# A change to a kernel

A Trainium2 kernel in Tile. Each change is traced through the code before it is run; then its result is given, and at the end why.

## The inputs

From the reference program:

~~~python
D_MODEL = 1024
BATCH = 1
SEQ = 1024
DEPTH = 1
GRID_W = 64
CTX_LEN = 256
EPS = 1e-6
RET_HEADS = 4
RET_QK_DIM = 128
RET_V_DIM = 256
RET_QK_WIDTH = RET_HEADS * RET_QK_DIM
RET_V_WIDTH = RET_HEADS * RET_V_DIM
RET_CHUNK = 128
ROPE_BASE = 10000.0
HY_WIDTH = 512
HY_SHORT = 3
HY_POS_DIM = 33
HY_BANDS = (HY_POS_DIM - 1) // 2
HY_FFN = 64
HY_DECAY_TARGET = 1e-2
HY_FAST_PCT = 0.3
HY_SLOW_PCT = 1.5
N_GROUPS = 4
EXPERTS_PER_GROUP = 8
N_EXPERTS = N_GROUPS * EXPERTS_PER_GROUP
TOP_K = 2
EXPERT_HIDDEN = 512
MOE_BLOCK = 128
IN_WIDTH = 2 * RET_QK_WIDTH + 2 * RET_V_WIDTH + 3 * HY_WIDTH + 2 * D_MODEL
IN_SPLITS = (RET_QK_WIDTH, 2 * RET_QK_WIDTH, 2 * RET_QK_WIDTH + RET_V_WIDTH, 2 * RET_QK_WIDTH + 2 * RET_V_WIDTH, 2 * RET_QK_WIDTH + 2 * RET_V_WIDTH + 3 * HY_WIDTH, 2 * RET_QK_WIDTH + 2 * RET_V_WIDTH + 3 * HY_WIDTH + D_MODEL)
MLA_HEADS = 8
QK_NOPE = 64
QK_ROPE = 32
V_DIM = 64
Q_LORA = 384
KV_LORA = 256
Q_BLOCK = 128
MLA_OUT = MLA_HEADS * V_DIM
def setup_inputs(seed=0):
    out = dict(first_inputs(seed))
    for name, value in second_inputs(seed + 1).items():
        if name != "x":
            out[name + "_2"] = value
    return out
def setup_inputs(seed=0):
    import zlib
    import numpy as np
    out = dict(_drawn_inputs(seed))
    spreads = {}
    factors = {'hy_conv_b': 4.084,
     'hy_ffn_b1': 6.079,
     'hy_ffn_freq': 5.954,
     'hy_ffn_b2': 4.314,
     'router_group_b': 4.868,
     'router_expert_b': 4.748,
     'q_norm_g_2': 8.0,
     'kv_norm_g_2': 4.656,
     'k_k_2': 39.064,
     'k_a_2': 3.049,
     'lnx_g_2': 20.345,
     'lnx_b_2': 44.181,
     'gate_b_2': 6.03,
     'router_group_b_2': 12.191,
     'router_expert_b_2': 16.449,
     'norm_final_g_2': 7.869,
     'norm_ffn_g_2': 5.235}
    for name, (base, spread) in spreads.items():
        noise = np.random.default_rng([zlib.crc32(name.encode()), seed]).standard_normal(out[name].shape)
        drawn = base * np.exp(spread * noise) if base else spread * noise
        out[name] = jnp.asarray(drawn.astype(out[name].dtype))
    for name, factor in factors.items():
        out[name] = (out[name] * factor).astype(out[name].dtype)
    return out
~~~

## The kernel

This version passes the check below. Parts that the changes do not touch are left out, as marked.

~~~python
import math
from contextlib import ExitStack
import numpy as np
import concourse.bass as bass
import concourse.tile as tile
from concourse import mybir
from concourse.masks import make_identity
F32 = mybir.dt.float32
F32R = mybir.dt.float32r
BF = mybir.dt.bfloat16
I32 = mybir.dt.int32
U32 = mybir.dt.uint32
AF = mybir.ActivationFunctionType
OP = mybir.AluOpType
PSUM = bass.MemoryType.PSUM
DRAM = bass.MemoryType.DRAM
P = 128
S = 1024
D = 1024
# ... lines 20 to 23 left out
def dram(t, offset, ap):
    return bass.AP(tensor=t.tensor, offset=t.offset + offset, ap=ap)
class Kern:
    def __init__(self, ctx, tc, I, out, dbg=None):
        self.ctx, self.tc, self.nc, self.I, self.out, self.dbg = ctx, tc, tc.nc, I, out, dbg or {}
        nc = self.nc
        self.const = ctx.enter_context(tc.tile_pool(name="const", bufs=1))
        self.dr = ctx.enter_context(tc.tile_pool(name="dr", bufs=1, space=DRAM))
        self.ident = self.const.tile([P, P], F32, name="ident")
# ... lines 33 to 49 left out
    def load_w(self, pool, parts, kt, raw_bufs=2, bufs=12, half=4, eng=None, tag="", lazy=False, width=512, rpool=None, gain=None):
# ... lines 51 to 62 left out
        def one(i, r):
# ... lines 64 to 115 left out
    def ada_part(self, pool, psum, part, name, bufs=4):
        nc, I = self.nc, self.I
        aw = I["ada_w"][0]
        ps = psum.tile([P, 512], F32, name="pada", tag="pt")
        bias = pool.tile([P, 512], F32, name="ada_bias", bufs=1)
        for r in range(4):
            nc.gpsimd.dma_start(bias[32 * r:32 * r + 2], dram(I["ada_b"], part * 2048 + r * 512, [[0, 2], [1, 512]]))
# ... lines 123 to 133 left out
        for r in range(4):
            nc.vector.tensor_tensor(a[32 * r:32 * r + 2], ps[32 * r:32 * r + 2], bias[32 * r:32 * r + 2], OP.add)
        return a
    def rows_T(self, pool, psum, row, ntile, A, B, hi, lo, name):
# ... lines 138 to 142 left out
        for m in range(ntile):
# ... lines 144 to 147 left out
            if m % g == g - 1:
# ... lines 149 to 152 left out
                for k in range(KT):
                    pt = psum.tile([P, 512], F32, name="ptr", tag="pt")
                    for i in range(g):
                        nc.tensor.transpose(pt[:, i * P:(i + 1) * P], xs[m0 + i][:, k * P:(k + 1) * P], self.ident)
                    sl = slice(m0 * P, (m + 1) * P)
                    t = pool.tile([P, 512], F32, name="tT", bufs=2)
                    nc.scalar.activation(t[:, :g * P], pt[:, :g * P], AF.Identity, scale=A[:, k:k + 1], bias=B[:, k:k + 1])
                    self.split(t[:, :g * P], hi[:, k, sl], lo[:, k, sl], hi_eng=nc.vector,
                               lo_eng=nc.gpsimd if k % 2 else None)
    def loaded_rows(self, pool, src, bufs=6, tag="xrow"):
# ... lines 163 to 167 left out
    def mix1_in(self, exz):
# ... lines 169 to 185 left out
        with tc.tile_pool(name="a1", bufs=2) as pool, tc.tile_pool(name="a1t", bufs=2, space=PSUM) as pst, \
# ... lines 187 to 193 left out
            def features(rp, order, one):
                for b0 in range(0, len(order), 4):
                    fs = order[b0:b0 + 4]
                    parts, i = [], 0
                    while i < 4:
                        n = 1
                        while i + n < 4 and fs[i + n] == fs[i] + n:
# ... lines 201 to 204 left out
                    for j, f in enumerate(fs):
                        js = slice(j * P, (j + 1) * P)
                        dst = one(f)
                        for t2 in range(2):
                            ps = psm.tile([P, 512], F32, name="ps")
                            sl = slice(t2 * 512, (t2 + 1) * 512)
# ... lines 211 to 214 left out
            def gate(f):
                bcol = col["g_b"][:, f:f + 1] if f < 8 else col["bT"][:, f - 8:f - 7]
                to = self.gT[f * P:(f + 1) * P] if f < 8 else self.gates[(f - 20) * P:(f - 19) * P]
                def put(ps, sl):
                    t = t512()
                    nc.scalar.activation(t, ps, AF.Silu if f < 8 else AF.Sigmoid, bias=bcol)
                    nc.gpsimd.dma_start(to[:, sl], t)
                return put
            with tc.tile_pool(name="a1r", bufs=2, side="right") as rp, tc.tile_pool(name="fl", bufs=1, side="right") as fp, \
                    tc.tile_pool(name="flm", bufs=2, space=PSUM) as psf:
                with tc.tile_pool(name="a1x", bufs=2) as xp:
# ... lines 226 to 233 left out
                    for j in range(4):
                        nc.tensor.transpose(pt[:, j * P:(j + 1) * P], a0[:, j * P:(j + 1) * P], self.ident)
# ... lines 236 to 247 left out
            with tc.tile_pool(name="a1v", bufs=2) as rp:
                with tc.tile_pool(name="ad", bufs=1, side="right") as adp, \
                        tc.tile_pool(name="adm", bufs=1, space=PSUM) as adm:
                    with tc.tile_pool(name="a1q", bufs=2, side="right") as qp:
# ... lines 252 to 259 left out
                zp = exz.enter_context(tc.tile_pool(name="hyz", bufs=2, side="right"))
# ... lines 261 to 263 left out
                with tc.tile_pool(name="a1h", bufs=2) as hp:
                    x1f, vf = range(12, 16), range(16, 20)
                    x1 = [None]
                    def hy(f):
# ... lines 268 to 271 left out
                        def put(ps, sl):
                            nc.scalar.activation(ut[:, 1 + sl.start:1 + sl.stop], ps, AF.Identity,
                                                 bias=col["bT"][:, c:c + 1])
# ... lines 275 to 287 left out
                            if f in vf:
# ... lines 289 to 291 left out
                                for par in range(2):
                                    pt = pst.tile([P, 512], F32, name="ptz", tag="pt")
                                    for st in range(4):
                                        nc.tensor.transpose(pt[:, st * P:(st + 1) * P],
                                                            acc[:, 256 * st + par:256 * (st + 1):2], self.ident)
# ... lines 297 to 308 left out
    def qkv(self, wp, rp, qp, pst, psm, AB, hh, hl, t512):
# ... lines 310 to 312 left out
        for blk in (2, 3, 0, 1):
# ... lines 314 to 317 left out
            if blk == 2:
                ch = qp.tile([P, KT, CTX], F32R, name="ch", bufs=1)
                cl = qp.tile([P, KT, CTX], F32R, name="cl", bufs=1)
                with tc.tile_pool(name="a1c", bufs=2, side="right") as xp:
# ... lines 322 to 324 left out
            nc.gpsimd.dma_start(bb, dram(b_in, blk * 512, [[0, P], [1, 512]]))
            for m in range(NT + (2 if blk else 0)):
                H, L, mm_ = (hh, hl, m) if m < NT else (ch, cl, m - NT)
                sl = slice(mm_ * P, (mm_ + 1) * P)
                ps = psm.tile([P, 512], F32, name="ps")
# ... lines 330 to 341 left out
                cosb = rope[:, m, 0, None, :].to_broadcast([P, 4, P])
# ... lines 343 to 347 left out
                for s_ in range(2):
                    for a_ in range(2):
                        nc.gpsimd.tensor_tensor(uv[:, :, a_, s_], tv[:, :, a_, 1 - s_],
                                                sn[:, a_, None, s_].to_broadcast([P, 4, 32]), OP.mult)
# ... lines 352 to 355 left out
                for hd in range(4):
                    nc.tensor.transpose(pt[:, hd * P:(hd + 1) * P], r[:, hd * P:(hd + 1) * P], self.ident)
                rT = t512()
                nc.scalar.activation(rT, pt, AF.Copy)
# ... lines 360 to 366 left out
        nc.vector.tensor_scalar(x, ps, freq, fb, op0=OP.mult, op1=OP.add)
# ... lines 368 to 379 left out
    def filters(self, outer, psm):
        nc, tc, I = self.nc, self.tc, self.I
        filt = outer.tile([P, 8, 1024], F32, name="filt", bufs=1)
        with tc.tile_pool(name="fg", bufs=2, side="right") as pool:
            one = lambda shape, name: pool.tile(shape, F32, name=name, bufs=1)
            w1, w2, w3 = one([33, 64], "fw1"), one([64, 64], "fw2"), one([64, 1024], "fw3")
            cols = one([64, 8], "fcols")
            feats = one([33, S], "feats")
            nc.gpsimd.dma_start(feats, I["k_feats"])
            nc.gpsimd.dma_start(w1, I["hy_ffn_w1"][0])
            for i, n in enumerate(("hy_ffn_freq", "hy_ffn_b1", "hy_ffn_b2")):
                nc.gpsimd.dma_start(cols[:, i:i + 1], dram(I[n], 0, [[1, 64], [1, 1]]))
            nc.gpsimd.dma_start(w2, I["hy_ffn_w2"][0])
            nc.gpsimd.dma_start(w3, I["hy_ffn_w3"][0])
            tcol, delta = one([P, 8], "tcol"), one([P, 512], "delta")
            nc.gpsimd.dma_start(tcol, I["k_tcol"])
            nc.gpsimd.dma_start(delta, dram(I["k_delta"], 0, [[0, P], [1, 512]]))
            for i in (1, 2):
                nc.vector.tensor_tensor(cols[:, 2 + i:3 + i], cols[:, i:i + 1], cols[:, 0:1], OP.mult)
            hid = [one([64, S], f"hid{i}") for i in range(2)]
            for i in range(2):
                for t2 in range(2):
                    sl = slice(t2 * 512, (t2 + 1) * 512)
                    ps = psm.tile([P, 512], F32, name="ps")
                    nc.tensor.matmul(ps[:64], lhsT=(w1, w2)[i], rhs=(feats, hid[0])[i][:, sl], start=True, stop=True)
                    self.sin_of(pool, hid[i][:, sl], ps[:64], cols[:, 0:1], cols[:, 3 + i:4 + i], 64)
            ones = one([P, P], "ones")
            nc.gpsimd.memset(ones, 1.0)
            l1 = [psm.tile([P, 512], F32, name="l1") for d in range(2)]
            for i in range(8):
                dec = pool.tile([P, 512], F32, name="dec")
                nc.scalar.activation(dec, delta, AF.Exp, scale=tcol[:, i:i + 1])
                for d in range(2):
                    dl = slice(d * 512, (d + 1) * 512)
                    ps = psm.tile([P, 512], F32, name="ps")
# ... lines 415 to 419 left out
            inv = one([P, 1024], "inv")
            for d in range(2):
                nc.vector.reciprocal(inv[:, d * 512:(d + 1) * 512], l1[d])
# ... lines 423 to 425 left out
    def filters_f(self, filt, psm):
        nc, tc, I = self.nc, self.tc, self.I
        self.Hf = self.scratch("Hf", [4, 512, 512])
        with tc.tile_pool(name="ff", bufs=2, side="right") as pool:
            one = lambda shape, name: pool.tile(shape, F32, name=name, bufs=1)
            for c in range(2):
                E = one([P, 4, 512], "Eev")
                for par in range(2):
                    w = self.load_w(pool, [I["k_dft"][par * 2 + c]], 4, raw_bufs=3, bufs=2, half=1, tag="f", lazy=True)
                    acc = [psm.tile([P, 512], F32, name=("ps", "l1")[f % 2]) for f in range(4)]
# ... lines 436 to 446 left out
                    for f in range(4):
                        if par == 0:
                            nc.scalar.activation(E[:, f], acc[f], AF.Copy, scale=1.0 / 1024)
# ... lines 450 to 455 left out
    def hyena(self, zp, zh, zl, raws, exz, exm):
# ... lines 457 to 460 left out
        with tc.tile_pool(name="hyd", bufs=1) as pool, tc.tile_pool(name="hyp", bufs=1) as pp, tc.tile_pool(name="hym", bufs=8, space=PSUM) as psm:
            mats = {}
            psum = lambda: psm.tile([P, 512], F32, name="ps")
# ... lines 464 to 473 left out
            with tc.tile_pool(name="hye", bufs=1) as ep:
                T = lambda: ep.tile([P, 512], F32, name="hyt512", bufs=7)
                for fg in ((0, 1), (2,), (3,)):
# ... lines 477 to 486 left out
                    for f in fg:
# ... lines 488 to 493 left out
                        for c in range(2):
                            e = T()
                            nc.scalar.activation(e, EO[f][c], AF.Copy)
# ... lines 497 to 521 left out
            self.wr = exm.enter_context(tc.tile_pool(name="wr", bufs=2, side="right"))
            op_ = exo.enter_context(tc.tile_pool(name="hyo", bufs=2, side="right"))
# ... lines 524 to 536 left out
            for c in range(4):
                nc.scalar.activation(y1[:, c], ps1[c], AF.Copy)
# ... lines 539 to 555 left out
    def log_sigmoid(self, pool, out, x, n):
        nc = self.nc
        T = lambda nm: pool.tile([P, n], F32, name=nm, bufs=1)
        y, d, s2, p = T("ls_y"), T("ls_d"), T("ls_s2"), T("ls_p")
        nc.scalar.activation(y, x, AF.Abs)
        nc.scalar.activation(y, y, AF.Exp, scale=-1.0)
        nc.vector.tensor_scalar(d, y, 2.0, None, op0=OP.add)
        nc.vector.reciprocal(d, d)
# ... lines 564 to 572 left out
    def decays(self, cp, tp):
        nc, I = self.nc, self.I
        ks = 128.0 ** -0.5
        T = lambda shape, name, dt=F32: tp.tile(shape, dt, name=name)
        dl, lg = T([P, 8], "dl"), T([P, 8], "lg")
        nc.gpsimd.dma_start(dl, dram(I["ret_decay_logit"], 0, [[0, P], [1, 8]]))
# ... lines 579 to 599 left out
        nc.scalar.activation(gc, lg, AF.Exp, scale=128.0)
        Dm = cp.tile([P, 4, P], F32, name="Dm")
        dq = cp.tile([P, 8, P], F32, name="dq")
        for h in range(4):
            nc.vector.tensor_scalar(Dm[:, h], dpos, lg[:, h:h + 1], None, op0=OP.mult)
            nc.vector.scalar_tensor_tensor(Dm[:, h], dneg, lg[:, 4 + h:5 + h], Dm[:, h], op0=OP.mult, op1=OP.add)
            nc.scalar.activation(dq[:, h], rowf, AF.Exp, scale=lg[:, h:h + 1])
            nc.scalar.activation(dq[:, 4 + h], rowb, AF.Exp, scale=lg[:, 4 + h:5 + h])
# ... lines 608 to 610 left out
    def retention(self, pst):
# ... lines 612 to 614 left out
        with tc.tile_pool(name="rtc", bufs=1, side="right") as cp:
            with tc.tile_pool(name="rts", bufs=1, side="right") as tp:
                dk, gc, dq, Dm = self.decays(cp, tp)
            with tc.tile_pool(name="rt", bufs=1, side="right") as pool, \
                    tc.tile_pool(name="rtm", bufs=1, space=PSUM) as psm:
                for h in range(4):
# ... lines 621 to 631 left out
                    def decayed(d, k):
                        kd = pool.tile([P, 4, P], F32, name="kd", bufs=2)[:, :k.shape[1]]
                        nc.scalar.activation(kd, k, AF.Copy, scale=dk[:, 4 * d + h:4 * d + h + 1])
# ... lines 635 to 659 left out
                    for c0 in range(0, NC, 4):
                        qd = pool.tile([P, 2, 4, P], F32, name="qd")
                        for d in range(2):
                            nc.gpsimd.tensor_tensor(qd[:, d], qT[:, c0 * P:(c0 + 4) * P].rearrange("p (c i) -> p c i", c=4),
                                                    dq[:, 4 * d + h, None, :].to_broadcast([P, 4, P]), OP.mult)
# ... lines 665 to 669 left out
                        nc.vector.tensor_tensor(A, pa, Dm[:, h, None, :].to_broadcast([P, 4, P]), OP.mult)
# ... lines 671 to 681 left out
                    for t2 in range(2):
                        cs, sl = slice(4 * t2, 4 * t2 + 4), slice(t2 * 512, (t2 + 1) * 512)
                        nc.gpsimd.tensor_tensor(o[:, cs], o[:, cs], ss[:, 1, cs, None].to_broadcast([P, 4, 256]), OP.mult)
                        for v in range(2):
# ... lines 686 to 689 left out
                            for c in range(4):
                                nc.tensor.transpose(pt[:, c * P:(c + 1) * P], o[:, 4 * t2 + c, v * P:(v + 1) * P], self.ident)
                            nc.vector.tensor_tensor(g, g, pt, OP.mult)
                            nc.gpsimd.dma_start(self.rgT[f * P:(f + 1) * P, sl], g)
    def merge(self, wp, rpool, psm, gates, projs, mixed, tanh=False, order=(0, 1), bufs=12, late=False):
        nc = self.nc
        for b0 in range(0, KT, 4):
            ws = []
            def acts(k0, H, L, src, t2):
                if b0 == 0 and src is not None:
                    sl = slice(t2 * 512, (t2 + 1) * 512)
# ... lines 701 to 721 left out
            for t2 in range(2):
                sl = slice(t2 * 512, (t2 + 1) * 512)
# ... lines 724 to 726 left out
                        ps = psm.tile([P, 512], F32, name="ps")
# ... lines 728 to 739 left out
    def mix1(self, exp):
        nc, tc, I = self.nc, self.tc, self.I
        wr = self.wr
        with tc.tile_pool(name="mx", bufs=1, side="right") as mp:
            mixed = mp.tile([P, KT, S], F32, name="mixed")
            with tc.tile_pool(name="mw", bufs=2) as wp, tc.tile_pool(name="mwm", bufs=8, space=PSUM) as psm, \
                    tc.tile_pool(name="mg", bufs=1) as gp, tc.tile_pool(name="mh", bufs=1) as hp:
                hl = [[p.tile([P, kt, S], F32R, name=nm + x) for x in "hl"] for p, nm, kt in ((gp, "rg", 8), (hp, "hy", 4))]
# ... lines 748 to 751 left out
    def early(self, ex, wr, n, **kw):
        pe = ex.enter_context(self.tc.tile_pool(name="pe" + kw.get("side", ""), bufs=n, **kw))
# ... lines 754 to 788 left out
                    ps = psm.tile([P, 512], F32, name="ps")
# ... lines 790 to 805 left out
    def scales1(self, pool):
        nc, I = self.nc, self.I
        def row(dst, src):
            nc.gpsimd.dma_start(dst, dram(src, 0, [[0, P], [1, D]]))
            return dst
        one = lambda name: pool.tile([P, D], F32, name=name, bufs=1)
        gt1, sh2 = (row(one(n), self.ada[0, 2 * i:]) for i, n in enumerate(("gt1", "sh2")))
        sc2, self.gt2 = (row(t, self.ada[1, 2 * i:]) for i, t in enumerate((pool.tile([P, D], F32, name="t"), self.const.tile([P, D], F32, name="gt2"))))
        g2 = row(one("g2"), I["norm2_g"])
        nc.vector.scalar_tensor_tensor(g2, sc2, 1.0, g2, op0=OP.add, op1=OP.mult)
        return gt1, g2, sh2
    def scales2(self, pool):
        g2 = pool.tile([P, D], F32, name="g2", bufs=1)
        self.nc.gpsimd.dma_start(g2, dram(self.I["norm_ffn_g_2"], 0, [[0, P], [1, D]]))
        return None, g2, None
    def router_weights(self, pool, sfx):
# ... lines 822 to 824 left out
        for c0, n, nm in ((0, 4, "group"), (4, 32, "expert")):
            nc.gpsimd.dma_start(rw[:, :, c0:c0 + n], I[f"router_{nm}_w{sfx}"][0].rearrange("(k p) n -> p k n", p=P))
            nc.gpsimd.dma_start(rb[:, c0:c0 + n], dram(I[f"router_{nm}_b{sfx}"], 0, [[0, P], [1, n]]))
        return rw, rb
    def logits(self, pool, pst, psm, x, rw):
        nc = self.nc
        xT = pool.tile([P, KT, P], F32, name="uT")
        for h in range(2):
            pt = pst.tile([P, 512], F32, name="pt")
            for k in range(4):
                nc.tensor.transpose(pt[:, k * P:(k + 1) * P], x[:, (4 * h + k) * P:(4 * h + k + 1) * P], self.ident)
            nc.scalar.activation(xT[:, 4 * h:4 * h + 4], pt.rearrange("p (k t) -> p k t", k=4), AF.Copy)
# ... lines 837 to 840 left out
    def router(self, pool, pst, psm, g2, sh2, sfx):
# ... lines 842 to 846 left out
        for k in range(KT):
            nc.tensor.transpose(pc[:, k:k + 1], g2[0:1, k * P:(k + 1) * P], self.ident[0:1, 0:1])
        gc = pool.tile([P, KT], F32, name="gc", bufs=1)
        nc.vector.tensor_copy(gc, pc[:, :KT])
        nc.vector.tensor_tensor(rw, rw, gc[:, :, None].to_broadcast([P, KT, 36]), OP.mult)
# ... lines 852 to 864 left out
    def first_zero(self, pool, hot, d, iota64, n, nm):
        nc = self.nc
        c = pool.tile([P, NT, n], F32, name=nm + "_c", bufs=1)
        i = pool.tile([P, NT], F32, name=nm + "_i", bufs=1)
        at = iota64[:, None, :n].to_broadcast([P, NT, n])
        nc.vector.scalar_tensor_tensor(c, d, 0.0, at, op0=OP.is_equal, op1=OP.mult)
        nc.vector.tensor_reduce(i, c, axis=mybir.AxisListType.X, op=OP.min)
        nc.vector.tensor_tensor(hot, at, i[:, :, None].to_broadcast([P, NT, n]), OP.is_equal)
    def below(self, pool, d, x, n, nm):
        mx = pool.tile([P, NT], F32, name=nm + "_m", bufs=1)
        self.nc.vector.tensor_reduce(mx, x, axis=mybir.AxisListType.X, op=OP.max)
        self.nc.vector.tensor_tensor(d, x, mx[:, :, None].to_broadcast([P, NT, n]), OP.subtract)
    def softmax(self, pool, out, d, n, nm):
        nc = self.nc
        z = pool.tile([P, NT], F32, name=nm + "_z", bufs=1)
        nc.scalar.activation(out, d, AF.Exp)
        nc.vector.tensor_reduce(z, out, axis=mybir.AxisListType.X, op=OP.add)
        nc.vector.reciprocal(z, z)
        nc.vector.tensor_tensor(out, out, z[:, :, None].to_broadcast([P, NT, n]), OP.mult)
# ... lines 884 to 910 left out
    def route(self, pool, psm, sfx, first, twin):
        nc = self.nc
        AX = mybir.AxisListType.X
        T = lambda s, k, dt=F32: pool.tile(s, dt, name="r_" + k, bufs=1)
# ... lines 915 to 919 left out
        gd, gh, gp, pst = T([P, NT, 4], "gd"), T([P, NT, 4], "gh"), T([P, NT, 4], "gp"), T([P, NT], "pst")
# ... lines 921 to 923 left out
        nc.vector.tensor_tensor(se, L[:, :, 4:36].rearrange("p m (g e) -> p m g e", g=4),
                                gh[:, :, :, None].to_broadcast([P, NT, 4, 8]), OP.mult)
# ... lines 926 to 929 left out
        for k in range(2):
            self.first_zero(pool, eh[:, k], d[k], iota64, 8, "r_ef")
            nc.vector.tensor_tensor(hot[:, k], gh[:, :, :, None].to_broadcast([P, NT, 4, 8]),
                                    eh[:, k, :, None, :].to_broadcast([P, NT, 4, 8]), OP.mult)
# ... lines 934 to 940 left out
        tot, pr = psm.tile([P, 512], F32, name="ps"), psm.tile([P, 512], F32, name="ps")
# ... lines 942 to 948 left out
        nc.vector.tensor_tensor(cmp, tot[:, :32, None].to_broadcast([P, 32, 7]),
                                over[:, None].to_broadcast([P, 32, 7]), OP.is_gt)
# ... lines 951 to 980 left out
        wide = lambda x: x[:, None].to_broadcast([P, NT, 32])
# ... lines 982 to 986 left out
        def picked(name, per, scale, op, by):
            big, x, out = T([P, 2, NT, 32], "big"), T([P, 2, NT], name), T([P, 2, NT], name + "i", I32)
            nc.vector.tensor_tensor(big, hv, per[:, None].to_broadcast([P, 2, NT, 32]), OP.mult)
            nc.vector.tensor_reduce(x, big, axis=AX, op=OP.add)
            nc.vector.tensor_scalar(out, x, scale, None, op0=OP.mult)
# ... lines 992 to 997 left out
        for k in range(2):
            ks = slice(k * NT, (k + 1) * NT)
            nc.vector.tensor_tensor(sh[:, ks], iota[:, None].to_broadcast([P, NT, P]),
                                    slot[:, ks, None].to_broadcast([P, NT, P]), OP.is_equal)
            nc.vector.tensor_tensor(h48[:, ks], iota[:, None, :NB].to_broadcast([P, NT, NB]),
                                    blk[:, ks, None].to_broadcast([P, NT, NB]), OP.is_equal)
            nc.vector.tensor_tensor(bt[:, k, :, 0], h48[:, ks], m8[:, :, None].to_broadcast([P, NT, NB]), OP.mult)
# ... lines 1005 to 1007 left out
        ps = psm.tile([P, 512], F32, name="ps")
# ... lines 1009 to 1012 left out
        nc.scalar.activation(fr[:, 1], ps[:, NB:2 * NB], AF.Copy)
# ... lines 1014 to 1017 left out
        pc = psm.tile([P, 512], F32, name="ps")
        if twin:
            nc.vector.scalar_tensor_tensor(oi[:, 0], place, part, num, op0=OP.is_equal, op1=OP.mult)
            nc.vector.tensor_reduce(col[:, 0:1], oi[:, 0], axis=AX, op=OP.add)
            nc.tensor.transpose(pc[0:1, 0:P], col[:, 0:1], self.ident)
# ... lines 1023 to 1026 left out
        nc.tensor.transpose(pc[0:1, P:2 * P], col[:, 1:2], self.ident)
# ... lines 1028 to 1030 left out
        nc.vector.tensor_reduce(pst, gp, axis=AX, op=OP.max)
# ... lines 1032 to 1034 left out
        nc.vector.tensor_tensor(te, eh, ep[:, None].to_broadcast([P, 2, NT, 8]), OP.mult)
        nc.vector.tensor_reduce(top, te, axis=AX, op=OP.add)
        nc.vector.tensor_tensor(den, top[:, 0], top[:, 1], OP.add)
        nc.vector.reciprocal(den, den)
        nc.vector.tensor_tensor(den, den, pst, OP.mult)
        nc.vector.tensor_tensor(wgt, top, den[:, None].to_broadcast([P, 2, NT]), OP.mult)
        w3, bw = T([P, 3, 2, NT], "w3", BF), T([P, 2, NT, 3, NB], "bt", BF)
        for j in range(3):
# ... lines 1043 to 1045 left out
            for k in range(2):
                nc.vector.tensor_tensor(bw[:, k, :, j], h48[:, k * NT:(k + 1) * NT],
                                        w3[:, j, k, :, None].to_broadcast([P, NT, NB]), OP.mult)
        ps = psm.tile([P, 512], F32, name="ps")
# ... lines 1050 to 1053 left out
    def expert_rows(self, pool, pst, ids):
# ... lines 1055 to 1059 left out
        for h in range(2):
            pt = pst.tile([P, 512], F32, name="pt")
            for k in range(4):
                nc.tensor.transpose(pt[:, k * P:(k + 1) * P], xg[:, (4 * h + k) * P:(4 * h + k + 1) * P], self.ident)
# ... lines 1064 to 1066 left out
    def expert(self, pool, wpool, pst, psm, blocks, dst, H, w13, w2, gt, engs=(None,) * 3, end=False):
        nc = self.nc
        hk = H // P
        def hidden(hp):
# ... lines 1071 to 1075 left out
            for k in range(hk):
                nc.tensor.transpose(pt[:, k * P:(k + 1) * P], s[:, k * P:(k + 1) * P], self.ident)
# ... lines 1078 to 1097 left out
        for (sh, sl), (_, ids, wgt) in zip(hid, blocks):
            y = pool.tile([P, D], F32, name="y", bufs=3)
            for b in range(2):
                bs = slice(b * 512, (b + 1) * 512)
                py = psm.tile([P, 512], F32, name="py", bufs=2)
# ... lines 1103 to 1108 left out
                nc.scalar.activation(y[:, bs], py, AF.Copy, scale=wgt)
# ... lines 1110 to 1143 left out
    def moe(self, sfx, H, gt, dst, first, twins, wside, rside):
# ... lines 1145 to 1147 left out
        with tc.tile_pool(name="mw" + sfx, bufs=1, side=wside) as wpool:
            with tc.tile_pool(name="mr" + sfx, bufs=1, side=rside) as rp, \
                    tc.tile_pool(name="mrm" + sfx, bufs=4, space=PSUM) as psm:
                idx, wsl, lst = self.route(rp, psm, sfx, first, len(twins))
            with tc.tile_pool(name="me" + sfx, bufs=2) as pool, tc.tile_pool(name="met" + sfx, bufs=2, space=PSUM) as pst, \
# ... lines 1153 to 1160 left out
                one = list(range(first)) + list(range(first + len(twins), 32))
                turns = []
                for t in range(32):
                    j = twins.index(t) if t in twins else None
                    turns.append([one.pop(0)] if j is None else [first + j, 32 + j])
# ... lines 1166 to 1191 left out
    def gain_row(self, pool, name):
        g = pool.tile([P, D], F32, name="gain", bufs=1)
        self.nc.gpsimd.dma_start(g, dram(self.I[name], 0, [[0, P], [1, D]]))
        return g
    def mix2(self, exm, exp):
        nc, tc, I = self.nc, self.tc, self.I
        wr = exm.enter_context(tc.tile_pool(name="wr2", bufs=2, side="right"))
        with tc.tile_pool(name="nx", bufs=1) as mp:
            mixed = mp.tile([P, KT, S], F32, name="mixed")
            with tc.tile_pool(name="nr", bufs=1, side="right") as rp, tc.tile_pool(name="nw", bufs=2, side="right") as wp, \
                    tc.tile_pool(name="ng", bufs=1) as gp, tc.tile_pool(name="nwm", bufs=6, space=PSUM) as psm:
                (rh, rl), (oh, ol) = [[p.tile([P, 4, S], F32R, name=nm + x) for x in "hl"] for nm, p in (("r", rp), ("o", gp))]
                self.merge(wp, wr, psm, self.gates2, [(I["w_br_rwkv_2"][0], 4, rh, rl, self.rwT),
                                                      (I["w_br_mla_2"][0], 4, oh, ol, self.oT)],
                           mixed, tanh=True, order=(1, 0), bufs=8, late=True)
            self.early(exp, wr, 4, side="right")
            self.out_proj(mixed, self.raw, I["w_out_2"][0], self.x2, self.x3, self.scales2, "_2")
    def body(self):
# ... lines 1210 to 1213 left out
        self.moe("", 512, self.gt2, self.x1, 2, (8, 15, 22), "left", "right")
# ... lines 1215 to 1219 left out
        self.moe("_2", 256, None, self.x3, 0, (), "right", "left")
# ... lines 1221 to 1229 left out
    def rows2(self, pool, psum, hi, lo):
        nc = self.nc
        g = self.gt2
        nc.sync.dma_start(g, dram(self.I["final_norm_g"], 0, [[0, P], [1, D]]))
        for m in range(NT):
# ... lines 1235 to 1247 left out
            nc.vector.tensor_scalar(dg, self.ident, ss[:, 3:4], None, op0=OP.mult)
# ... lines 1249 to 1255 left out
    def mix2_in(self, ex, exm):
# ... lines 1257 to 1264 left out
        with tc.tile_pool(name="c1", bufs=2) as pool:
            hh = pool.tile([P, KT, S], F32R, name="hh", bufs=1)
            hl = pool.tile([P, KT, S], F32R, name="hl", bufs=1)
            with tc.tile_pool(name="c1t", bufs=2, space=PSUM) as pst, tc.tile_pool(name="c1m", bufs=4, space=PSUM) as psm:
                col = self.col2
                with tc.tile_pool(name="c1w", bufs=2) as wp:
# ... lines 1271 to 1275 left out
                    with tc.tile_pool(name="c1q", bufs=2) as qp:
                        rope = qp.tile([P, NT, 2, 32], F32, name="rope2", bufs=1)
                        nc.gpsimd.dma_start(rope, I["k_rope2"].rearrange("(m p) a d -> p m a d", p=P))
                        def rot(dst, src, m, nh, w):
                            d_, s_ = dst[:, :, w - 32:], src
                            tmp = qp.tile([P, 8, 32], F32, name="rtmp")[:, :nh]
                            nc.vector.tensor_tensor(tmp[:, :, 0:16], s_[:, :, 16:32],
                                                    rope[:, m, None, 1, 0:16].to_broadcast([P, nh, 16]), OP.mult)
                            nc.vector.tensor_tensor(tmp[:, :, 16:32], s_[:, :, 0:16],
                                                    rope[:, m, None, 1, 16:32].to_broadcast([P, nh, 16]), OP.mult)
                            nc.vector.tensor_tensor(d_, s_, rope[:, m, None, 0].to_broadcast([P, nh, 32]), OP.mult)
# ... lines 1287 to 1290 left out
                        for blk in range(2):
# ... lines 1292 to 1298 left out
                            for m in range(NT):
                                sl = slice(m * P, (m + 1) * P)
                                ps = psm.tile([P, 512], F32, name="ps")
# ... lines 1302 to 1310 left out
                                if m % 4 == 3:
# ... lines 1312 to 1316 left out
                                    for k in range(n):
                                        pt = pst.tile([P, 512], F32, name="ptz", tag="pt")
                                        for i in range(4):
                                            nc.tensor.transpose(pt[:, i * P:(i + 1) * P], zz[m - 3 + i][:, k * P:(k + 1) * P],
                                                                self.ident)
                                        t = t512()
                                        nc.scalar.activation(t, pt, AF.Copy, scale=gain[:, k:k + 1])
                                        self.split(t, H[:, k, ts], L[:, k, ts])
                        wuq = [self.load_w(wp, [I["w_uq_2"][0][:, b * 384:(b + 1) * 384]], 3, bufs=10, half=2) for b in range(2)]
                        for m in range(NT):
                            sl = slice(m * P, (m + 1) * P)
                            q = qp.tile([P, 8, 96], F32, name="qk")
                            for b in range(2):
                                ps = psm.tile([P, 512], F32, name="ps")
# ... lines 1331 to 1334 left out
                                nc.scalar.activation(qb[:, :, :64], pv[:, :, :64], AF.Copy)
# ... lines 1336 to 1338 left out
                        for m in range(NT):
# ... lines 1340 to 1342 left out
                            for b in range(2):
                                ps = psm.tile([P, 512], F32, name="ps")
# ... lines 1345 to 1347 left out
                                nc.scalar.activation(kk[:, 4 * b:4 * b + 4, :64], pv[:, :, :64], AF.Copy)
                                nc.scalar.activation(vv[:, 4 * b:4 * b + 4], pv[:, :, 64:], AF.Copy)
                            nc.vector.tensor_copy(kk[:, :, 64:], krope[:, m, None].to_broadcast([P, 8, 32]))
# ... lines 1351 to 1356 left out
            self.ri = ex.enter_context(tc.tile_pool(name="ri", bufs=1, side="right"))
# ... lines 1358 to 1366 left out
    def feat_in(self, wp, psm, hh, hl, fs, width=4):
        nc, tc, I, col = self.nc, self.tc, self.I, self.col2
        w_in = I["w_in_2"][0]
        with ExitStack() as ex:
# ... lines 1371 to 1380 left out
            while i0 < len(fs):
                n = 1
                while n < width and i0 + n < len(fs) and fs[i0 + n] == fs[i0] + n:
# ... lines 1384 to 1387 left out
                for j in range(n):
# ... lines 1389 to 1394 left out
                    for t2 in range(2):
                        ps = psm.tile([P, 512], F32, name="ps")
                        sl = slice(t2 * 512, (t2 + 1) * 512)
                        for k in range(KT):
                            self.mm3(ps, wh[k][:, js], wl[k][:, js], hh[:, k, sl], hl[:, k, sl], k == 0, k == KT - 1)
                        if rk:
                            nc.scalar.activation(zt[:, 1 + t2 * 512:1 + (t2 + 1) * 512], ps, AF.Copy)
                        else:
                            t = fp.tile([P, 512], F32, name="t512", bufs=3)
                            nc.scalar.activation(t, ps, AF.Tanh, scale=0.5, bias=gb[:, f - 15:f - 14])
# ... lines 1405 to 1413 left out
    def mla_values(self, pool):
        nc = self.nc
        self.oT = self.scratch("oT", [512, S])
        self.psum2 = self.scratch("psum2", [8, 2, 2, 512])
        V = pool.tile([P, NT, 8, 129], F32R, name="V", bufs=1)
        one = pool.tile([P, NT, 8], F32, name="vone", bufs=1)
        nc.vector.memset(one, 1.0)
        nc.vector.tensor_copy(V[:, :, :, 64], one)
        for m in range(0, NT, 2):
            v = pool.tile([P, 1024], F32, name="v", bufs=2).rearrange("p (m c) -> p m c", m=2)
            nc.sync.dma_start(v, self.vN2[m * P:(m + 2) * P].rearrange("(m p) c -> p m c", p=P))
            v = v.rearrange("p m (h d) -> p m h d", h=8)
            self.split(v, V[:, m:m + 2, :, 0:64], V[:, m:m + 2, :, 65:129])
        return V
    def mla_head(self, pool, pst, h, out):
        nc = self.nc
        src, hs = {}, slice(h * 96, (h + 1) * 96)
# ... lines 1431 to 1442 stand in the diff
                pt = pst.tile([P, 512], F32, name="pt")
                for i in range(4):
                    nc.tensor.transpose(pt[:96, i * P:(i + 1) * P], src[nm][:, 4 * t2 + i], self.ident)
                sl = slice(t2 * 512, (t2 + 1) * 512)
                self.split(pt[:96], out[nm][0][:96, sl], out[nm][1][:, sl])
                yield
        mx = pool.tile([P, 3, NT], F32, name="mx")
        for m in range(NT):
            for b in range(2):
                ps = pst.tile([P, 512], F32, name="pt")
                nc.tensor.matmul(ps, lhsT=out["q"][0][:96, m * P:(m + 1) * P], rhs=out["k"][0][:96, b * 512:(b + 1) * 512],
                                 start=True, stop=True)
                nc.vector.tensor_reduce(mx[:, b, m:m + 1], ps, axis=mybir.AxisListType.X, op=OP.max)
            yield
        nc.vector.tensor_tensor(mx[:, 2], mx[:, 0], mx[:, 1], OP.max)
        for t2 in range(2):
            pt = pst.tile([P, 512], F32, name="pt")
            for i in range(4):
                nc.tensor.matmul(pt[96:97, i * P:(i + 1) * P], lhsT=mx[:, 2, 4 * t2 + i:4 * t2 + i + 1], rhs=self.ident,
                                 start=True, stop=True, tile_position=(0, 96))
            nc.scalar.activation(out["q"][0][96:97, t2 * 512:(t2 + 1) * 512], pt[96:97], AF.Copy, scale=-1.0)
            yield
# ... lines 1465 to 1471 stand in the diff
            (kh, kl), (qh, ql) = T["k"], T["q"]
            T = {}
            nx = self.mla_head(pool, pst, h + 1, T) if h < 7 else iter(())
            todo = []
            def av(t2, po, k, ph, pl):
                vh, vl = V[:, k, h, 0:65], V[:, k, h, 65:129]
                nc.tensor.matmul(po[:65], lhsT=vh, rhs=ph, start=(k == 0), stop=False)
# ... lines 1479 to 1496 stand in the diff
                for k in range(NT):
                    ks = slice(k * P, (k + 1) * P)
                    ps = pss.tile([P, 512], F32, name="ps")
                    nc.tensor.matmul(ps, lhsT=kh[:, ks], rhs=qh[:, sl], start=True, stop=False)
                    nc.tensor.matmul(ps, lhsT=kh[:96, ks], rhs=ql[:, sl], start=False, stop=False)
                    nc.tensor.matmul(ps, lhsT=kl[:, ks], rhs=qh[:96, sl], start=False, stop=True)
                    p = pool.tile([P, 512], F32, name="p", bufs=3)
                    nc.scalar.activation(p, ps, AF.Exp, scale=scale)
                    ph = pool.tile([P, 512], F32R, name="ph", bufs=3)
# ... lines 1506 to 1511 stand in the diff
            for a in todo:
# ... lines 1513 to 1518 stand in the diff
        self.vs = self.scratch("vs", [16, P, 4, 64])
        self.load_hsel(pool)
        ks = []
        for p in range(4):
            k = pool.tile([P, S], F32, name="kk", bufs=4)
            nc.sync.dma_start(k, self.rkk[1, p * P:(p + 1) * P])
            ks.append(k)
        for t2 in range(2):
            sl = slice(t2 * 512, (t2 + 1) * 512)
            pv = psm.tile([P, 512], F32, name="pk", tag="pt")
            for p in range(4):
                sq = pool.tile([P, 512], F32, name="sq")
                nc.scalar.activation(sq, ks[p][:, sl], AF.Square, scale=col["k_k"][:, p:p + 1])
# ... lines 1532 to 1535 left out
            nc.vector.reciprocal(nr, nr)
# ... lines 1537 to 1542 left out
        for p in range(4):
# ... lines 1544 to 1548 left out
            for w0_ in range(0, 17, 4):
                nw = min(4, 17 - w0_)
                pt = psm.tile([P, 4, P], F32, name="pk", tag="pt")
                for i in range(nw):
                    nc.tensor.transpose(pt[:, i], v[:, (w0_ + i) * 64:(w0_ + i) * 64 + P], self.ident)
                ne = min(nw, 16 - w0_)
                if ne > 0:
                    nc.scalar.activation(vt[64:, w0_:w0_ + ne], pt[64:, :ne, 0:64], AF.Copy)
# ... lines 1557 to 1559 left out
    def rwkv_prep(self, pool, psm, psg):
# ... lines 1561 to 1574 left out
        one = lambda shape, name: pool.tile(shape, F32, name=name, bufs=1)
        tri, gm = one([P, 2, P], "tri"), one([P, 2, P], "gm")
        nc.gpsimd.dma_start(tri, I["k_tri"])
        nc.gpsimd.dma_start(gm, I["k_gmask"])
        half = one([P, 12], "half")
        nc.vector.tensor_scalar(half[:, 0:8], col["a0"], 0.5, None, op0=OP.mult)
        nc.vector.tensor_scalar(half[:, 8:12], col["k_a"], 0.5, None, op0=OP.mult)
        aup, ad = one([P, 512], "aup"), one([P, S], "ad")
        nc.sync.dma_start(aup, I["a_up_2"][0].rearrange("d r c -> (d r) c"))
        nc.sync.dma_start(ad, self.zs[1664:1792])
        for d in range(2):
# ... lines 1586 to 1592 left out
            for p, q in [(p, 2 * half + i) for half in (range(2) if d == 0 else (1, 0)) for p in range(4) for i in range(2)]:
# ... lines 1594 to 1603 left out
                T = lambda nm, n=2: pool.tile([P, Q], F32, name=nm, bufs=n)
# ... lines 1605 to 1607 left out
                ps = psm.tile([P, 512], F32, name="ps")
                nc.tensor.matmul(ps[:, :Q], lhsT=aup[dr, pr], rhs=ad[dr, qs], start=True, stop=True)
                nc.scalar.activation(a, ps[:, :Q], AF.Tanh, scale=0.5, bias=half[:, 4 * d + p:4 * d + p + 1])
                sig = pool.tile([P, 2, P], F32, name="sig")
                ps = psm.tile([P, 512], F32, name="ps")
# ... lines 1613 to 1615 left out
                nc.scalar.activation(sig, ps[:, :Q].rearrange("p (i c) -> p i c", i=2), AF.Tanh, scale=0.5)
# ... lines 1617 to 1624 left out
                pc = psm.tile([P, 512], F32, name="ps")
# ... lines 1626 to 1628 left out
                nc.scalar.activation(en, pc[:, :Q], AF.Exp, scale=-1.0)
# ... lines 1630 to 1650 left out
                for x in range(2):
                    nc.vector.tensor_tensor(G[x], pg[x], gm[:, d, None, :].to_broadcast([P, NC, P]), OP.mult)
# ... lines 1653 to 1657 left out
                nc.sync.dma_start(dram(self.lm[d], m0 * 4096, [[64, P], [8 * 4096, NC], [1, 64]]), G[0][:, :, 0:64])
                bs = pool.tile([P, NC, P], F32, name="bs")
                nc.gpsimd.tensor_tensor(bs, ab[:, :, 128:256], self.dcs[:, d, cq, p:p + 1].to_broadcast([P, NC, P]),
                                        OP.mult)
                pt = psg.tile([P, NC, P], F32, name="pg")
                for c in range(NC):
                    nc.tensor.transpose(pt[:, c], bs[:, c], self.ident)
                bk = pool.tile([P, NC, P], F32, name="bkn")
                nc.scalar.activation(bk, pt, AF.Copy)
# ... lines 1667 to 1688 left out
    def rwkv_inverse2(self, pool, psum, d, tags, groups):
# ... lines 1690 to 1692 left out
        for g in groups:
# ... lines 1694 to 1696 left out
            nc.sync.dma_start(Z, dram(self.zm[d], g * 16 * 8192, [[64, P], [8192, 16], [1, 64]]))
            for h in range(2):
                nc.sync.dma_start(ZT[64 * h + b1:64 * h + b1 + 32],
                                    dram(self.zt[d], (g * 32 + h) * 1024, [[32, 32], [2048, 16], [1, 32]]))
            r1, r2 = [[slice(64 * h + b, 64 * h + b + 32) for h in range(2)] for b in (b1, b2)]
            c2 = slice(b2, b2 + 32)
            for lhs, l, rhs, r, rows, out, where in ((Z, c2, ZT, slice(0, 32), r1, r2, A),
# ... lines 1704 to 1709 left out
                nc.scalar.activation(where[out[0]], ps[out[0]], AF.Copy)
# ... lines 1711 to 1713 left out
    def rwkv_scan(self, pool, psc):
        nc, tc, I = self.nc, self.tc, self.I
        self.yd = [self.scratch(f"yd{i}", [512, S]) for i in range(2)]
        T8 = lambda nm, n=2: pool.tile([P, 2, 4, 64], F32, name=nm, bufs=n)
        PS = lambda nm: psc.tile([P, 2, 4, 64], F32, name=nm, tag="pa", bufs=1)
# ... lines 1719 to 1723 left out
        for i in range(16):
# ... lines 1725 to 1742 left out
            for d, c in enumerate(cs):
                for h in range(2):
                    nc.gpsimd.tensor_tensor(Wd[hs[h], d], W[hs[h], d, :, h],
                                            self.dcs[hs[h], d, c, :, None].to_broadcast([64, 4, 64]), OP.mult)
# ... lines 1747 to 1752 left out
            py = psc.tile([P, 2, 4, 64], F32, name="py", bufs=1)
# ... lines 1754 to 1760 left out
            nc.scalar.activation(W[hs[0], :, :, 0], pu[hs[0]], AF.Copy)
# ... lines 1762 to 1768 left out
            for d, j, h in DJH:
                mm(py[hs[h], d, j], lhsT=W[hs[h], d, j, h], rhs=gb[hs[h], d, j], start=False, stop=(d == 1 and j == 3),
                   tile_position=pos(h, h))
            y = T8("y", 1)
            nc.scalar.activation(y, py, AF.Copy)
            for d, c in enumerate(cs):
                nc.sync.dma_start(self.yd[d][:, c * 64:(c + 1) * 64].rearrange("(p q) t -> q p t", p=4), y[:, d])
            W = Wn
            yield
    def mixers2(self, ex):
# ... lines 1779 to 1785 stand in the diff
                psc = ps(exc, "rsc", 1)
                for i, _ in enumerate(self.rwkv_scan(p1, psc)):
                    if i == 6:
                        self.rwkv_inverse(self.ri, 1, slice(0, 64))
                        self.rwkv_inverse2(self.ri, psc, 1, ("pa", "py"), (1, 0))
                for _ in range(4):
# ... lines 1792 to 1798 stand in the diff
                    pass
    def rwkv_pre(self, pool, psm):
        nc, I = self.nc, self.I
        gd = pool.tile([P, S], F32, name="gd", bufs=1)
        gup = pool.tile([P, 512], F32, name="gup", bufs=1)
        bones = pool.tile([P, P], F32, name="bones", bufs=1)
        nc.gpsimd.dma_start(bones, self.I["k_bones"])
        self.load_hsel(pool)
        nc.sync.dma_start(gd, self.zs[1792:1920])
        nc.sync.dma_start(gup, I["g_up_2"][0])
        nc.scalar.activation(gd, gd, AF.Tanh, scale=0.5)
        nc.vector.tensor_scalar(gd, gd, 0.5, 0.5, op0=OP.mult, op1=OP.add)
        pre = {}
        for t2 in range(2):
            for p in range(4):
                sl, pr = slice(t2 * 512, (t2 + 1) * 512), slice(p * P, (p + 1) * P)
# ... lines 1815 to 1819 left out
                ps = psm.tile([P, 512], F32, name="ps")
# ... lines 1821 to 1823 left out
                ps = psm.tile([P, 512], F32, name="ps")
                nc.tensor.matmul(ps, lhsT=gup[:, pr], rhs=gd[:, sl], start=True, stop=True)
                g = pool.tile([P, 512], F32, name="g", bufs=8)
                nc.scalar.activation(g, ps, AF.Copy)
                pre[t2, p] = bo, g
        return pre
    def rwkv_out(self, pool, psm, pre):
# ... lines 1831 to 1833 left out
        for t2 in range(2):
            sl = slice(t2 * 512, (t2 + 1) * 512)
# ... lines 1836 to 1840 left out
                ps = psm.tile([P, 512], F32, name="ps")
# ... lines 1842 to 1852 left out
            for p in range(4):
                pr = slice(p * P, (p + 1) * P)
                y, (bo, g) = yc[p], pre[t2, p]
                ps = psm.tile([P, 512], F32, name="ps")
                self.head_spread(ps, p, rs)
                nc.vector.tensor_tensor(y, y, ps, OP.mult)
                nc.scalar.activation(y, y, AF.Identity, scale=col["lnx_g"][:, p:p + 1], bias=col["lnx_b"][:, p:p + 1])
# ... lines 1860 to 1870 left out
        self.nc.tensor.matmul(ps, lhsT=self.hsel[r, P + 32:], rhs=x[r], start=True, stop=True, tile_position=(32 * p, 0))
# ... lines 1872 to 1935 left out
~~~

## The check

Each version is built for the chip and then run in the instruction-level simulator with its race detector on. The run must end, and the outputs must be finite and agree with the reference within bounds. A version can fail by a data race, a semaphore race, a deadlock, NaN or inf, wrong values, a read of memory that it has not written, or a refusal by the build. The simulator fills memory that was never written with NaN and refuses most reads of bytes that still belong to an earlier tile. Tile gives a tile its slot at its first write; tiles of one tag take their slots in the order in which the code first writes them, while other ready work may be reordered; a deadlock over slots is found when the kernel is built. The race detector takes semaphore waits and drains, with what follows from them, as order. Queue order serves between TensorE's matmuls and transposes, except in the row-tile case below; on another engine it does not order a compute instruction's write after an earlier compute instruction's read, whatever the distance. It also counts as data races, when nothing orders them, two engines on one PSUM bank and 32-partition quadrant, reads included; two matmuls from different row tiles of one tiling mode into one bank and quadrant; and two Pool instructions in which different Q7 cores both read or both write the same 16 partitions, the cores being counted from each operand's start partition. A wait on an engine's compute instruction covers its earlier compute instructions. Most reads of SBUF or PSUM bytes last written under another tensor's name are refused, padding included.

## Change 1, to the kernel above

~~~diff
--- before.py
+++ after.py
@@ -1431,12 +1431,12 @@
         for nm, dsrc in (("k", self.KN), ("q", self.qN)):
             src[nm] = pool.tile([P, NT, 96], F32, name="src" + nm)
             nc.sync.dma_start(src[nm], dsrc[:, hs].rearrange("(m p) d -> p m d", p=P))
-            out[nm] = pool.tile([97, S], F32R, name=nm + "h"), pool.tile([96, S], F32R, name=nm + "l")
-        one = pool.tile([P, S], F32, name="one", bufs=1)
-        if h == 0:
-            nc.gpsimd.memset(one[96:97], 1.0)
-            self.one = one
-        nc.scalar.activation(out["k"][0][96:97], self.one[96:97], AF.Copy)
+            if h < 2:
+                self.heads[h][nm] = [pool.tile([96 + x, S], F32R, name=f"{nm}{x}{h}", bufs=1) for x in (1, 0)]
+            out[nm] = self.heads[h % 2][nm]
+        if h < 2:
+            nc.scalar.activation(out["k"][0][96:97].rearrange("p (a b) -> p a b", a=8),
+                                 self.ident[96:97, None, :].to_broadcast([1, 8, P]), AF.Identity, scale=0.0, bias=1.0)
         yield
         for nm in "kq":
             for t2 in range(2):
@@ -1465,7 +1465,7 @@
     def mla(self, pool, V, pss, pst, pso):
         nc = self.nc
         scale = 96.0 ** -0.5
-        T = {}
+        T, self.later, self.heads = {}, [], ({}, {})
         for _ in self.mla_head(pool, pst, 0, T):
             pass
         for h in range(8):
@@ -1479,18 +1479,21 @@
                 nc.tensor.matmul(po[:64], lhsT=vl, rhs=ph, start=False, stop=False)
                 nc.tensor.matmul(po[:65], lhsT=vh, rhs=pl, start=False, stop=(k == NT - 1))
                 if k == NT - 1:
-                    o = pool.tile([65, 512], F32, name="o")
+                    o = pool.tile([65, 512], F32, name="o", bufs=3)
                     nc.scalar.activation(o, po[:65], AF.Copy)
                     z = self.psum2[h, t2]
                     nc.sync.dma_start(z[0:1], o[64:65])
                     r = pool.tile([P, 2, 4], F32, name="zr")
                     nc.sync.dma_start(r[:, 0], z[0].rearrange("(p m) -> p m", p=P))
-                    nc.vector.reciprocal(r[:, 1], r[:, 0])
-                    nc.sync.dma_start(z[1].rearrange("(p m) -> p m", p=P), r[:, 1])
                     zb = pool.tile([64, 512], F32, name="zb")
-                    nc.sync.dma_start(zb, dram(z[1], 0, [[0, 64], [1, 512]]))
-                    nc.gpsimd.tensor_tensor(o[:64], o[:64], zb, OP.mult)
-                    nc.gpsimd.dma_start(self.oT[h * 64:(h + 1) * 64, t2 * 512:(t2 + 1) * 512], o[:64])
+                    def inverse():
+                        nc.vector.reciprocal(r[:, 1], r[:, 0])
+                        nc.sync.dma_start(z[1].rearrange("(p m) -> p m", p=P), r[:, 1])
+                        nc.sync.dma_start(zb, dram(z[1], 0, [[0, 64], [1, 512]]))
+                    def scaled(h=h):
+                        nc.gpsimd.tensor_tensor(o[:64], o[:64], zb, OP.mult)
+                        nc.gpsimd.dma_start(self.oT[h * 64:(h + 1) * 64, t2 * 512:(t2 + 1) * 512], o[:64])
+                    self.later += [[6, inverse], [12, scaled]]
             for t2 in range(2):
                 po = pso.tile([P, 512], F32, name="po")
                 sl = slice(t2 * 512, (t2 + 1) * 512)
@@ -1506,6 +1509,10 @@
                     pl = pool.tile([P, 512], F32R, name="pl", bufs=3)
                     self.split(p, ph, pl)
                     next(nx, None)
+                    for x in self.later:
+                        x[0] -= 1
+                    while self.later and self.later[0][0] <= 0:
+                        self.later.pop(0)[1]()
                     todo.append((t2, po, k, ph, pl))
                     if len(todo) > 1:
                         av(*todo.pop(0))
@@ -1513,6 +1520,9 @@
                 av(*a)
             for _ in nx:
                 pass
+            if h == 7:
+                for x in self.later:
+                    x[1]()
             yield
     def rwkv_keys(self, pool, psm):
         nc, col = self.nc, self.col2
@@ -1779,7 +1789,7 @@
         tc = self.tc
         ps = lambda c, nm, n, **kw: c.enter_context(tc.tile_pool(name=nm, bufs=n, space=PSUM, **kw))
         with tc.tile_pool(name="ml", bufs=2) as p2, ExitStack() as exs:
-            pst, pso, pss = ps(exs, "mlt", 2, side="right"), ps(exs, "mlo", 2), ps(exs, "mls", 2)
+            pst, pso, pss = ps(exs, "mlt", 1, side="right"), ps(exs, "mlo", 2), ps(exs, "mls", 2)
             V = self.mla_values(p2)
             mla = self.mla(p2, V, pss, pst, pso)
             with tc.tile_pool(name="rs", bufs=2) as p1, ExitStack() as exc:
@@ -1792,7 +1802,7 @@
                     next(mla)
             ex.close()
             with tc.tile_pool(name="ro", bufs=2, side="right") as p1, ExitStack() as exc:
-                psc = ps(exc, "rom", 1)
+                psc = ps(exc, "rom", 2)
                 pre = self.rwkv_pre(p1, psc)
                 self.rwkv_out(p1, psc, pre)
                 for _ in mla:
~~~

### Trace

1. Hunks in order.
   - `mla_head`: the per-call `out[nm]` tiles become eight persistent tiles in `self.heads`. The `one` tile and its memset go. Row 96 of k is written only for `h < 2`, from `self.ident`.
   - `mla`: adds `self.later` and `self.heads`.
   - `av`: tag `o` goes from 2 to 3 slots, and the reciprocal and scaling become closures with counts 6 and 12.
   - k loop: counts down and runs due closures. After head 7 the remainder is run.
   - PSUM: pool `mlt` goes from 2 to 1 and `rom` from 1 to 2.

2. Do the persistent tiles collide by name? `f"{nm}{x}{h}"` gives k10, k00, k11, k01 and the same four with q, all distinct. x=1 is [97, S] and x=0 is [96, S], the same shapes as before. `out[nm]` is now a list of two, so `(kh, kl), (qh, ql) = T["k"], T["q"]` still unpacks, as do `out[nm][0]` and `out[nm][1]`. The tiles stay live in pool `ml`, which encloses the whole generator. Distinct.

3. Is a tile overwritten while an older head still reads it? During h=0, `mla_head(..., 1, T)` creates and fills set 1. During h=1, head 2 fills set 0, which head 0 read. Head 0's score matmuls were all traced in its own k loops before h=1 began, so in program order the write follows the reads, and Tile adds the WAR wait on the same tile. During h=6, head 7 fills set 1, last read at h=5. The `T = {}` rebinding happens after kh, kl, qh and ql are unpacked, and those names keep set h%2. No overlap with set (h+1)%2.

4. Row 96 of k for later heads: who writes it? `lhsT=kh[:, ks]` reads 97 rows. Heads 0 and 1 write row 96 of k10 and k11. Later heads write only `out[nm][0][:96, sl]`, so 1.0 stays under the same tile name. For q, `out["q"][0][96:97, ...]` is written for both t2 halves on every head. The maxima matmuls read `[:96]` only. Every row read has been written.

5. Is the new activation legal and finite? Input `self.ident[96:97, None, :]` broadcast is [1, 8, 128]. Output row 96 of 1024 columns is viewed as [1, 8, 128] too. The broadcast is a zero step in the free dimension, with partition taken from dim 0. ACT computes func(scale·in + bias); the identity holds finite values, since `make_identity` fills it and passing transposes use it, so 0·in + 1 = 1.0. The Trainium skill's page on ScalarE states that scale and bias may be immediates. Identity is already used with a bias column. How the builder lowers a constant bias of 1.0 is not printed, and no line shows a refusal.

6. Closures: which values do they hold? `o`, `z`, `r`, `zb` and `t2` are locals or parameters of one `av` call, so each call has its own cells. `h=h` in `scaled` is bound when defined, before the outer h advances, because `todo` is drained inside the same h. `inverse` does not use h. Correct bindings.

7. The countdown by hand. The k=7 `av` of t2=0 runs in t2=1, k=0, after that trip's tick. Ticks at k=1 to 6 reach 0, so inverse runs at k=6. Tick 7 is k=7, then five ticks of the next head's t2=0 (k=0 to 4): scaled runs at k=4. The t2=1 `av` runs in `for a in todo` after the loops. Its inverse runs at next head t2=0, k=5, and scaled at t2=1, k=3. The FIFO head test never blocks a due entry, since due trips ascend in list order.

8. Can slots deadlock? Tag `o`: o0(h) lives from (h, t2=1, k=0) to (h+1, t2=0, k=4); o1(h) from the end of h to (h+1, t2=1, k=3); o0(h+1) starts at (h+1, t2=1, k=0). At most two are live at a new write, with three slots. `zr`: r0 ends at (h, t2=1, k=6), before r1 begins. `zb` is allocated early but takes its slot at the DMA inside inverse: zb0 spans (h, t2=1, k=6) to (h+1, t2=0, k=4), zb1 starts at k=5. Two slots suffice for both, and writes of each tag follow code order.

9. Last head. At the end of h=7, the list holds scaled for t2=0, then inverse and scaled for t2=1. `for x in self.later: x[1]()` runs them in that order, before the final yield, so all 16 blocks of `oT` are stored before the merge reads it. DRAM `psum2` slices differ per (h, t2), and the write-then-read through `z[1]` is unchanged in order; the waits are Tile's. Complete.

10. `mlt` with one slot. `mla_head` takes `pt` or `ps`, writes it on PE and reads it on another engine before the next is taken. No call holds two. A new tile waits for the previous reader, whose inputs precede it in program order. `mx[:, 2]` needs only the reduces. PE waits on DVE, but that DVE read never depends on a later PE instruction. Slower, no cycle.

11. Banks. Before: mlt 2, mlo 2, mls 2 make 6, leaving 2 for `rsc`, whose printed tags `pa` and `py` have `bufs=1`. Now 5 + 2 = 7 there. For `rom`, printed tiles carry only the name `ps`: 5 + 2 = 7 of 8. A second name in the omitted lines of `rwkv_out` could raise this; those lines are not shown. SBUF: eight tiles of 4 KiB equal the former four tags times two; `one` frees 4 KiB, `o` adds 2 KiB.

12. `rom` with two slots serves `ps`: rotation only loosens waits, and every tile remains written before it is read.

13. Weighing. No race, stale read or cycle follows from the printed lines. The riskiest new access is a later head reading k row 96 from an earlier write, closed by `out[nm][0][:96, sl]`, which never touches that row. The residual risks are the hidden `rom` tag count and the constant bias. The forecast is a pass.

Verdict before the run: it passes the check (chance of passing: 77 in 100).

### Result

The version passed the check.

## Why change 1 passed

A near version produced NaN or inf:

~~~text
NonfiniteError: oT_22663 has 32768 nan elements, 12.5%
~~~

From that version to this one:

~~~diff
--- before.py
+++ after.py
@@ -1491,5 +1491,5 @@
                         nc.sync.dma_start(z[1].rearrange("(p m) -> p m", p=P), r[:, 1])
                         nc.sync.dma_start(zb, dram(z[1], 0, [[0, 64], [1, 512]]))
-                    def scaled():
+                    def scaled(h=h):
                         nc.gpsimd.tensor_tensor(o[:64], o[:64], zb, OP.mult)
                         nc.gpsimd.dma_start(self.oT[h * 64:(h + 1) * 64, t2 * 512:(t2 + 1) * 512], o[:64])
~~~

The place that could most easily have broken is the delayed store. `self.later += [[6, inverse], [12, scaled]]` postpones `scaled` by twelve trips. The `t2` = 0 store of a head therefore runs in the next head's `t2` = 0, `k` = 4 trip, and the `t2` = 1 store in its `t2` = 1, `k` = 3 trip. By then the generator's loop variable `h` has advanced. `def scaled(h=h):` fixes the row block when the closure is made, while `o`, `zb` and `t2` belong to one `av` call.

The near version had `def scaled():`, the only line that differs. A Python closure looks `h` up when it runs, so `self.oT[h * 64:(h + 1) * 64, ...]` addressed the next head's block. Heads 0 to 6 stored to blocks 1 to 7. Head 7, flushed under `if h == 7:`, stored to block 7 again. Block 0 was never written.

The message fits: one head of eight is 12.5%, and 64 rows × 512 columns is 32768 elements, which matches a read of one 512-column half of `oT` (likely, since the reading line is left out). The deciding rule is Python's late binding, from the code. The simulator's NaN fill of unwritten memory, from the check, made it visible. That blocks 1 to 6 would also hold the wrong heads follows from the code; no run shows it.

On a chip. No chip run of this version is shown, and a pass in the simulator leaves that open.

The trace in hindsight. Step 6 decided it: it saw that `h=h` in `scaled` is bound when defined, the very line the near version lacks. Step 7 gives the trips that make the binding necessary, and a recount agrees: six ticks to `k` = 6, then twelve to the next head's `k` = 4. Step 9's flush order and its 16 blocks also hold.

The pass settles, for the build and simulator, the doubts left open in steps 5 and 11: the constant `bias=1.0` was accepted, and the `rom` pool fitted with two slots. Both had rested on lines not printed.

To carry over. When stores are postponed into closures that run in a later trip of a loop, check each captured name: one that belongs to the enclosing loop must be bound at definition, or the store goes to a later trip's block and leaves the first one unwritten.
